# A change to a kernel

A Trainium2 kernel in Tile for eight cores. Each change is traced through the code before it is run; then its result is given, and at the end why.

## The inputs

From the reference program:

~~~python
D_MODEL = 1024
BATCH = 1
SEQ = 256
DEPTH = 2
PLE_DIM = 256
EPS = 1e-6
N_ATTN_HEADS = 8
N_BUCKETS = 32
MAX_DISTANCE = 128
SC_WIDTH = D_MODEL // 2
CONV_WIDTH = 3
SWA_HEADS = N_ATTN_HEADS
SWA_KV_HEADS = 2
SWA_HEAD_DIM = (D_MODEL // 2) // SWA_HEADS
SWA_WINDOW = 128
SWA_BLOCK = 128
SWA_Q_WIDTH = SWA_HEADS * SWA_HEAD_DIM
SWA_KV_WIDTH = SWA_KV_HEADS * SWA_HEAD_DIM
D_IN_EVEN = 3 * SC_WIDTH + SWA_Q_WIDTH + 2 * SWA_KV_WIDTH
MOBA_HEADS = N_ATTN_HEADS
MOBA_HEAD_DIM = D_MODEL // MOBA_HEADS
MOBA_BLOCK = 256
MOBA_TOPK = 3
MOBA_Q_CHUNK = 32
D_FF = ((8 * D_MODEL // 3 + 127) // 128) * 128
N_EXPERTS = 8
TOP_K = 2
D_FF_EXPERT = 7 * D_MODEL // 2
N_EVEN = (DEPTH + 1) // 2
N_ODD = DEPTH // 2
kernel_name = "hybrid_conv_swa_moba_moe_trunk"
_drawn_inputs = setup_float32
def setup_float32(seed: int = 0) -> dict:
    key = jax.random.key(0)
    ks = iter(jax.random.split(key, 40))
    f32 = jnp.float32
    def dense(shape, fan_in):
        return jax.random.normal(next(ks), shape, f32) * (fan_in ** -0.5)
    def gain(shape):
        return 1.0 + 0.05 * jax.random.normal(next(ks), shape, f32)
    return {
        "x": jax.random.normal(next(ks), (BATCH, SEQ, D_MODEL), f32),
        "p": jax.random.normal(next(ks), (DEPTH, BATCH, SEQ, PLE_DIM), f32),
        "rel_bias": 0.5 * jax.random.normal(next(ks), (N_BUCKETS, N_ATTN_HEADS), f32),
        "final_norm": gain((D_MODEL,)),
        "e_norm_mix": gain((N_EVEN, D_MODEL)),
        "e_w_in": dense((N_EVEN, D_MODEL, D_IN_EVEN), D_MODEL),
        "e_conv_w": dense((N_EVEN, CONV_WIDTH, SC_WIDTH), CONV_WIDTH),
        "e_sinks": 0.5 * jax.random.normal(next(ks), (N_EVEN, SWA_HEADS), f32),
        "e_w_out": dense((N_EVEN, SC_WIDTH + SWA_Q_WIDTH, D_MODEL), SC_WIDTH + SWA_Q_WIDTH),
        "e_norm_ffn": gain((N_EVEN, D_MODEL)),
        "e_ffn_gate": dense((N_EVEN, D_MODEL, D_FF), D_MODEL),
        "e_ffn_up": dense((N_EVEN, D_MODEL, D_FF), D_MODEL),
        "e_ffn_down": dense((N_EVEN, D_FF, D_MODEL), D_FF),
        "e_norm_ple": gain((N_EVEN, D_MODEL)),
        "e_ple_gate": dense((N_EVEN, D_MODEL, D_MODEL), D_MODEL),
        "e_ple_proj": dense((N_EVEN, PLE_DIM, D_MODEL), PLE_DIM),
        "o_norm_mix": gain((N_ODD, D_MODEL)),
        "o_w_qkv": dense((N_ODD, D_MODEL, 3 * D_MODEL), D_MODEL),
        "o_w_o": dense((N_ODD, D_MODEL, D_MODEL), D_MODEL),
        "o_norm_ffn": gain((N_ODD, D_MODEL)),
        "o_router": dense((N_ODD, D_MODEL, N_EXPERTS), D_MODEL),
        "o_exp_gate": dense((N_ODD, N_EXPERTS, D_MODEL, D_FF_EXPERT), D_MODEL),
        "o_exp_up": dense((N_ODD, N_EXPERTS, D_MODEL, D_FF_EXPERT), D_MODEL),
        "o_exp_down": dense((N_ODD, N_EXPERTS, D_FF_EXPERT, D_MODEL), D_FF_EXPERT),
        "o_norm_ple": gain((N_ODD, D_MODEL)),
        "o_ple_gate": dense((N_ODD, D_MODEL, D_MODEL), D_MODEL),
        "o_ple_proj": dense((N_ODD, PLE_DIM, D_MODEL), PLE_DIM),
    }
def setup_float32(seed=0):
    import zlib
    import numpy as np
    out = dict(_drawn_inputs(seed))
    spreads = {}
    factors = {'e_sinks': 4.742, 'o_norm_ple': 66.872, 'e_norm_ple': 3.262, 'o_norm_mix': 2.96}
    for name, (base, spread) in spreads.items():
        noise = np.random.default_rng([zlib.crc32(name.encode()), seed]).standard_normal(out[name].shape)
        drawn = base * np.exp(spread * noise) if base else spread * noise
        out[name] = jnp.asarray(drawn.astype(out[name].dtype))
    for name, factor in factors.items():
        out[name] = (out[name] * factor).astype(out[name].dtype)
    return out
def setup_inputs():
    return {k: jnp.asarray(v).astype(jnp.bfloat16) for k, v in setup_float32(0).items()}
~~~

## The kernel

This version passes the check below.

~~~python
import math
import numpy as np
import concourse.bass as bass
from concourse import mybir
BF = mybir.dt.bfloat16
F32 = mybir.dt.float32
FH = mybir.dt.float16
U32 = mybir.dt.uint32
I32 = mybir.dt.int32
ACTF = mybir.ActivationFunctionType
ALU = mybir.AluOpType
AX = mybir.AxisListType
C8 = ("core_a", "core_b", "hbm")
G8 = [list(range(8))]
NEG = -1.0e30
EPS = 1e-6
def input_shard_spec():
    return {
        "e_ffn_gate": (None, None, C8),
        "e_ffn_up": (None, None, C8),
        "e_ffn_down": (None, C8, None),
        "o_w_o": (None, C8, None),
        "o_exp_gate": (None, C8, None, None),
        "o_exp_up": (None, C8, None, None),
        "o_exp_down": (None, C8, None, None),
    }
def _bucket(d):
    d = np.maximum(d, 0).astype(np.int32)
    me = 16
    sc = np.log(np.maximum(d, me).astype(np.float32) / np.float32(me)) / np.float32(math.log(128 / me))
    large = np.minimum(me + (sc * np.float32(32 - me)).astype(np.int32), 31)
    return np.where(d < me, d, large)
def _consts():
    import ml_dtypes
    bf = ml_dtypes.bfloat16
    p = np.arange(128)
    ident = np.eye(128)
    anti = np.eye(128)[::-1]
    upper = (p[:, None] <= p[None, :]).astype(np.float64)
    iota = np.broadcast_to(np.arange(1, 257)[None, :], (128, 256))
    pack = np.concatenate([ident, anti, upper, np.ones((128, 128)), iota], axis=1).astype(bf)
    gm = ((p[:, None] % 32) == (p[None, :] % 32)).astype(np.float32) / 1024.0
    x = np.arange(384)
    d = 255 - x
    oh = np.zeros((33, 768))
    for i, hi in enumerate((128, 256)):
        ok = (d >= 0) & (d < hi)
        b = np.where(ok, _bucket(d), 32)
        oh[b, i * 384 + x] = 1.0
    return pack, gm, oh.astype(bf)
def kernel(tc, ins, outs):
    nc = tc.nc
    out = outs[0]
    CAP = 96
    pack_np, gm_np, oh_np = _consts()
    pack_d = nc.inline_tensor(pack_np, name="c_pack")
    gm_d = nc.inline_tensor(gm_np, name="c_gm")
    oh_d = nc.inline_tensor(oh_np, name="c_oh")
    V, S, T, GP, SY = nc.vector, nc.scalar, nc.tensor, nc.gpsimd, nc.sync
    def allgather(dst, src, pat, **sizes):
        with tc.collective(replica_groups=G8, shared_outs=[dst], sems=1) as cc:
            (r,) = cc.sems
            inc = cc.remote_dma_broadcast_einops(dst, src, remote_sem=r, repeat=pat, sizes=sizes or None)
            cc.wait_inc(r, inc, acquire=[dst])
    def reduce_exchange(dst, src):
        with tc.collective(replica_groups=G8, shared_outs=[dst[:]], sems=1) as cc:
            (r,) = cc.sems
            inc = 0
            for g in range(2):
                inc += cc.remote_dma_broadcast_einops(dst[64 * g:64 * g + 64], src[:, 4 * g:4 * g + 4, :], remote_sem=r, rearrange="R (S p) m f -> S (m p) R f")
            cc.wait_inc(r, inc, acquire=[dst[:]])
    KB8 = 8192
    with tc.manual_schedule(engines={mybir.EngineType.SP, mybir.EngineType.Activation, mybir.EngineType.PE, mybir.EngineType.DVE}), tc.sbuf_pool(name="W", bufs=1) as wpool, tc.sbuf_pool(name="P", bufs=1) as pool, tc.psum_pool(name="PS", bufs=2) as psp:
        _n = [0]
        regions = {"M": [6 * KB8, 99008], "F": [99008, 118272], "E": [118272, 138752], "Q": [138752, 21 * KB8], "G": [0, 3 * KB8]}
        def wtile(shape, dt, off, name):
            _n[0] += 1
            return wpool.tile(shape, dt, name=name + str(_n[0]), offset=off)
        def ra(region, shape, dt=BF, name="e"):
            n = int(np.prod(shape[1:])) * (4 if dt == F32 else 2)
            n = (n + 31) // 32 * 32
            r = regions[region]
            assert r[0] + n <= r[1], (region, name, r, n)
            off = r[0]
            r[0] += n
            return wtile(shape, dt, off, name)
        def sb(shape, dt=BF, name=None, tag=None, bufs=1):
            _n[0] += 1
            nm = (name or "t") + str(_n[0])
            return pool.tile(shape, dt, name=nm, tag=tag or nm, bufs=bufs)
        def wk(name="wk"):
            return sb([128, 256], F32, name=name, tag="wk", bufs=3)
        def tiny(shape, dt=F32, name="ty"):
            return sb(shape, dt, name=name, tag="tiny%d" % (int(np.prod(shape[1:]))), bufs=8)
        def xlt(name="xl"):
            return sb([128, 256], FH, name=name, tag="xl", bufs=3)
        def xch(name, dt=FH):
            return sb([128, 8, 256], dt, name=name, tag="xch", bufs=2)
        def snd(name):
            return sb([128, 8, 256], FH, name=name, tag="snd", bufs=1)
        def hnew():
            return sb([128, 256], F32, name="h", tag="h", bufs=2)
        def psA(shape, dt=F32):
            return psp.tile(shape, dt, tag="A", bufs=4, name="psA")
        def psB(shape, dt=F32):
            return psp.tile(shape, dt, tag="B", bufs=1, name="psB")
        def psC(shape, dt=F32):
            return psp.tile(shape, dt, tag="C", bufs=2, name="psC")
        dum = sb([128, 512], name="dum")
        V.memset(dum[:], 0.0)
        dps = psp.tile([128, 512], F32, tag="D", bufs=1, name="psD")
        def warm(n, w=512):
            for _ in range(n):
                T.matmul(dps[:, 0:w], dum[:, 0:128], dum[:, 0:w], start=True, stop=True)
        wg, wu, wd = [None] * 7, [None] * 7, [None] * 7
        pack = sb([128, 768], name="pack")
        gm = sb([128, 128], F32, name="gm")
        ident, anti, upper, ones = (pack[:, i * 128:(i + 1) * 128] for i in range(4))
        iota = pack[:, 512:768]
        epsc = sb([128, 1], F32, name="epsc")
        V.memset(epsc[:], EPS)
        def rmsL(h, gain, dst, sq_dve=False):
            sq = wk()
            ss = tiny([128, 1])
            if sq_dve:
                V.scalar_tensor_tensor(out=sq[:], in0=h[:], scalar=1.0, in1=h[:], op0=ALU.mult, op1=ALU.mult, accum_out=ss[:])
            else:
                S.activation(out=sq[:], in_=h[:], func=ACTF.Square, accum_out=ss[:])
            ps = psC([128, 1])
            warm(3)
            T.matmul(ps[:], gm[:], ss[:], start=True, stop=True)
            warm(3)
            rs = tiny([128, 1])
            S.activation(out=rs[:], in_=ps[:], func=ACTF.Ln, bias=epsc[:])
            S.activation(out=rs[:], in_=rs[:], func=ACTF.Exp, scale=-0.5)
            V.scalar_tensor_tensor(out=dst[:, 0:128], in0=h[:, 0:128], scalar=rs[:], in1=gain[:, 0:128], op0=ALU.mult, op1=ALU.mult)
            return V.scalar_tensor_tensor(out=dst[:, 128:256], in0=h[:, 128:256], scalar=rs[:], in1=gain[:, 128:256], op0=ALU.mult, op1=ALU.mult)
        def transL(xn, dst, vec_only=False):
            for s in range(2):
                ps = psC([128, 128], FH)
                T.transpose(ps[:], xn[:, s * 128:(s + 1) * 128], id16[:])
                i = (S.copy if s == 0 and not vec_only else V.tensor_copy)(out=dst[:, s * 128:(s + 1) * 128], in_=ps[:])
            return i
        def sumL(recv, h_old):
            ps = psA([128, 256])
            for r in range(8):
                T.matmul(ps[:], ident, recv[:, r, :], start=(r == 0), stop=(r == 7))
            h = hnew()
            i = V.tensor_tensor(out=h[:], in0=ps[:], in1=h_old[:], op=ALU.add)
            return h, i
        def agview(ag):
            return ag[:].rearrange("p r (s j t u) -> p s j t r u", s=2, j=4, t=2)
        def send_partial(lhs_list, rhs_list, send):
            sv = send[:].rearrange("p (j t) f -> p t j f", t=2)
            n = len(lhs_list)
            regs = [(t, hf, psA([128, 512])) for hf in range(2) for t in (1, 0)]
            for i in range(n - 1):
                for t, hf, ps in regs:
                    T.matmul(ps[:], lhs_list[i](t), rhs_list[i][:, hf * 512:(hf + 1) * 512], start=(i == 0), stop=False)
            for t, hf, ps in regs:
                T.matmul(ps[:], lhs_list[n - 1](t), rhs_list[n - 1][:, hf * 512:(hf + 1) * 512], start=(n == 1), stop=True)
                eng = V.tensor_copy if t == 1 else S.copy
                i_ = eng(out=sv[:, t, 2 * hf:2 * hf + 2, :], in_=ps[:].rearrange("p (j f) -> p j f", j=2))
            return i_
        def att_bias(H, ncol):
            L = []
            for t in (1, 0):
                lo = 128 if t == 0 else 0
                w, nk = ncol - lo, 256 - lo
                ps = psA([128, 260])
                T.matmul(ps[:, 0:w], anti, H[:, lo:ncol], start=True, stop=False)
                L.append((t, w, nk, ps))
            return L
        def att_logits(L, qT, kT):
            for t, w, nk, ps in L:
                T.matmul(ps[:, 0:nk], qT[:, t * 128:(t + 1) * 128], kT[:, 0:nk], start=False, stop=True)
            return L
        def attention(L, vtok, opart, hd, dst, mid=None, late=None):
            PT = sb([128, 3, 128], FH, name="PT", tag="PT")
            pst = psC([128, 3, 128], FH)
            pes, pbs = [], []
            nms = []
            for t, w, nk, ps in L:
                nm = tiny([128, 1])
                V.tensor_reduce(out=nm[:], in_=ps[:, 0:w], axis=AX.X, op=ALU.max, negate=True)
                nms.append(nm)
            for (t, w, nk, ps), nm in zip(L, nms):
                pe = sb([128, 260], FH, name="pe", tag="pe", bufs=2)
                sm = tiny([128, 1])
                S.activation(out=pe[:, 0:w], in_=ps[:, 0:w], func=ACTF.Exp, bias=nm[:], accum_out=sm[:])
                pes.append((pe, sm))
            m = mid() if mid is not None else None
            warm(3)
            for (t, w, nk, ps), (pe, sm) in zip(L, pes):
                rc = tiny([128, 1])
                V.reciprocal(rc[:], sm[:])
                pb = sb([128, 256], FH, name="pb", tag="pb", bufs=2)
                V.tensor_scalar(out=pb[:, 0:nk], in0=pe[:, 0:nk], scalar1=rc[:], scalar2=None, op0=ALU.mult)
                for b in range(nk // 128):
                    T.transpose(pst[:, t + b, :], pb[:, b * 128:(b + 1) * 128], id16[:])
                if t == 1:
                    S.copy(out=PT[:, 1:3, :], in_=pst[:, 1:3, :])
                else:
                    V.tensor_copy(out=PT[:, 0, :], in_=pst[:, 0, :])
            if late is not None:
                late(m)
            po = psA([128, 256])
            sl = slice(opart, opart + hd)
            T.matmul(po[sl, 128:256], vtok[:, 0, :], PT[:, 1, :], start=True, stop=False)
            T.matmul(po[sl, 128:256], vtok[:, 1, :], PT[:, 2, :], start=False, stop=True)
            V.tensor_copy(out=dst[sl, 128:256], in_=po[sl, 128:256])
            T.matmul(po[sl, 0:128], vtok[:, 0, :], PT[:, 0, :], start=True, stop=True)
            S.copy(out=dst[sl, 0:128], in_=po[sl, 0:128])
        def ple(xnT, wgt, pple, h):
            ps = psA([128, 256])
            for j in range(4):
                for jj in range(4):
                    for s in range(2):
                        k = 2 * jj + s
                        T.matmul(ps[32 * j:32 * j + 32, :], xnT[:, s * 128 + jj * 32:s * 128 + jj * 32 + 32], wgt[:, k, j * 256:(j + 1) * 256],
                                 start=(k == 0), stop=(k == 7), tile_position=(0, 32 * j))
            th = wk()
            S.activation(out=th[:], in_=ps[:], func=ACTF.Tanh, scale=0.5)
            S.preload_act_table_set("natural_log_exp_and_others")
            g1 = wk()
            V.scalar_tensor_tensor(out=g1[:], in0=th[:], scalar=1.0, in1=pple[:], op0=ALU.add, op1=ALU.mult)
            h2 = hnew()
            i = V.tensor_tensor(out=h2[:], in0=g1[:], in1=h[:], op=ALU.add)
            return h2, i
        def gate(dma, on):
            if on is not None:
                tc.add_manual_dep(dma.ins, on.ins.name, mybir.DependencyInfo(mybir.DependencyClass.Sync, mybir.DependencyReason.DATA), reason="pace")
        def gainL(name, reg=None, late=False):
            g = ra(reg, [128, 256], name="gain") if reg else sb([128, 256], name="gain")
            src = (ins[name] if name == "final_norm" else ins[name][0])
            base = src[0:1]
            (SY if late else GP).dma_start(out=g[:], in_=bass.AP(tensor=base.tensor, offset=base.offset, ap=[[256, 4], [0, 32], [1, 256]]))
            return g
        def pple_load(i, pown, gpid):
            psrc = ins["p"][i, 0].rearrange("(t r u) f -> r t u f", t=2, r=8)
            GP.dma_start(out=pown[:], in_=psrc[bass.ds(gpid, 1)].squeeze(0))
        def pple_of(pown, wproj):
            ps = psC([128, 2, 32], BF)
            for k in range(2):
                T.transpose(ps[:, k, :], pown[:, k * 128:(k + 1) * 128], ident[0:32, 0:32])
            pT = sb([128, 2, 32], name="pT", tag="pT")
            V.tensor_copy(pT[:], ps[:])
            pp = psA([128, 256])
            for j in range(4):
                for k in range(2):
                    T.matmul(pp[32 * j:32 * j + 32, :], pT[:, k, :], wproj[:, k, j * 256:(j + 1) * 256], start=(k == 0), stop=(k == 1), tile_position=(0, 32 * j))
            r = sb([128, 256], F32, name="pple")
            S.activation(out=r[:], in_=pp[:], func=ACTF.Copy, scale=0.5)
            return r
        queue = []
        def issue(n, on=None):
            for _ in range(min(n, len(queue))):
                gate(queue.pop(0)(), on)
                on = None
        def qdma(out_, in_):
            queue.append(lambda: SY.dma_start(out=out_, in_=in_))
        def qchunk(lst, c, unit, kind):
            def mk(hf):
                def go():
                    if lst[c] is None:
                        lst[c] = wtile([128, 8, 512], BF, unit * KB8, "w" + kind)
                    if kind == "d":
                        i0 = c * 8 + 4 * hf
                        h_, b0 = i0 // 28, i0 % 28
                        src = ins["o_exp_down"][0, 0].rearrange("(b p) d -> p b d", p=128)[:, b0:b0 + 4, h_ * 512:h_ * 512 + 512]
                        return SY.dma_start(out=lst[c][:, 4 * hf:4 * hf + 4, :], in_=src)
                    nm = "o_exp_gate" if kind == "g" else "o_exp_up"
                    src = ins[nm][0, 0].rearrange("(k p) f -> p k f", p=128)[:, 4 * hf:4 * hf + 4, c * 512:(c + 1) * 512]
                    return SY.dma_start(out=lst[c][:, 4 * hf:4 * hf + 4, :], in_=src)
                return go
            queue.extend([mk(0), mk(1)])
        send = snd("send")
        if True:
            x = ra("M", [128, 2, 1024], name="x")
            xr = ins["x"][0].rearrange("(t p) d -> p t d", p=128)
            S.dma_start(out=x[:, 0, :], in_=xr[:, 0, :])
            SY.dma_start(out=x[:, 1, :], in_=xr[:, 1, :])
            S.dma_start(out=pack[:, 0:256], in_=pack_d[:, 0:256])
            gm1 = ra("M", [1, 1024], name="gm1")
            S.dma_start(out=gm1[:], in_=ins["e_norm_mix"][0:1, :])
            oh = ra("M", [33, 768], name="oh")
            S.dma_start(out=oh[:], in_=oh_d[:, :])
            S.preload_act_table_set("natural_log_exp_and_others")
            pid = SY.partition_id()
            gpid = GP.partition_id()
            rb = ra("M", [33, 2], name="rb")
            V.memset(rb[:], NEG)
            SY.dma_start(out=rb[0:32, 0:1], in_=ins["rel_bias"][:, bass.ds(pid, 1)])
            gsb = ra("M", [1, 768], name="gsb")
            one1 = sb([1, 128], name="one1")
            V.memset(one1[:], 1.0)
            id16 = sb([128, 128], FH, name="id16")
            V.tensor_copy(id16[:], ident)
            warm(8)
            gps = []
            for hh in range(2):
                gp_ = psA([128, 512])
                T.matmul(gp_[:], one1[:], gm1[:, hh * 512:(hh + 1) * 512], start=True, stop=True)
                gps.append(gp_)
            pgs = []
            for i in range(2):
                pg = psC([1, 384])
                T.matmul(pg[:], rb[:, 0:1], oh[:, i * 384:(i + 1) * 384], start=True, stop=True)
                pgs.append(pg)
            wz = ra("M", [128, 8, 6, 64], name="wz")
            win = ins["e_w_in"][0].rearrange("(k p) c -> p k c", p=128)
            kvo = (pid // 4) * 64
            for i, o in ((1, 1536 + pid * 64), (0, pid * 64), (3, 2048 + kvo), (2, 512 + pid * 64), (5, 2176 + kvo), (4, 1024 + pid * 64)):
                SY.dma_start(out=wz[:, :, i, :], in_=win[:, :, bass.ds(o, 64)])
            GP.dma_start(out=gm[:], in_=gm_d[:, :])
            GP.dma_start(out=pack[:, 256:768], in_=pack_d[:, 256:768])
            Hs = ra("M", [128, 257], name="Hs")
            Hm = ra("Q", [128, 256], name="Hm")
            SY.dma_start(out=Hs[:, 256:257], in_=ins["e_sinks"][0:1, bass.ds(pid, 1)].broadcast_to([128, 1]))
            cw = ra("M", [64, 3], name="cw")
            SY.dma_start(out=cw[:], in_=ins["e_conv_w"][0, :, bass.ds(pid * 64, 64)].rearrange("w c -> c w"))
            cwf = ra("M", [64, 3], F32, name="cwf")
            dcw = ra("M", [64, 3, 64], name="dcw")
            x0 = ra("M", [128, 256], name="x0")
            xsrc = ins["x"][0].rearrange("(t r u) (j f) -> r j t u f", t=2, r=8, j=4)
            for j in range(4):
                GP.dma_start(out=x0[32 * j:32 * j + 32, :], in_=xsrc[bass.ds(gpid, 1), j].squeeze(0))
            g_ffn0 = gainL("e_norm_ffn", reg="Q")
            g_ple0 = gainL("e_norm_ple", reg="Q")
            pown0 = sb([32, 256], name="pown")
            pown1 = sb([32, 256], name="pown")
            pple_load(0, pown0, gpid)
            pple_load(1, pown1, gpid)
            g_mix1 = gainL("o_norm_mix", reg="Q")
            g_ffn1 = gainL("o_norm_ffn")
            wr = sb([128, 8, 8], name="wr")
            GP.dma_start(out=wr[:], in_=ins["o_router"][0].rearrange("(k p) e -> p k e", p=128))
            wout = ra("M", [128, 1024], name="wout")
            for hf in range(2):
                SY.dma_start(out=wout[64 * hf:64 * hf + 64, :], in_=ins["e_w_out"][0, bass.ds(pid * 64 + 512 * hf, 64), :])
            wfg = ra("F", [128, 8, 352], name="wfg")
            wfu = ra("F", [128, 8, 352], name="wfu")
            SY.dma_start(out=wfg[:], in_=ins["e_ffn_gate"][0].rearrange("(k p) c -> p k c", p=128))
            wfd = ra("F", [128, 3, 1024], name="wfd")
            qdma(wfd[:, 0:2, :], ins["e_ffn_down"][0, 0:256, :].rearrange("(b p) d -> p b d", p=128))
            qdma(wfd[0:96, 2, :], ins["e_ffn_down"][0, 256:352, :])
            wpg = ra("E", [128, 8, 1024], name="wpg")
            wpp = ra("E", [128, 2, 1024], name="wpp")
            qdma(wpp[:], ins["e_ple_proj"][0].rearrange("(k p) c -> p k c", p=128))
            for i in range(4):
                qdma(wpg[:, 2 * i:2 * i + 2, :], ins["e_ple_gate"][0].rearrange("(k p) c -> p k c", p=128)[:, 2 * i:2 * i + 2, :])
            wqkv = ra("Q", [128, 8, 3, 128], name="wqkv")
            qsrc = ins["o_w_qkv"][0].rearrange("(k p) c -> p k c", p=128)
            for i in range(3):
                qdma(wqkv[:, :, i, :], qsrc[:, :, bass.ds(i * 1024 + pid * 128, 128)])
            wo = ra("Q", [128, 1024], name="wo")
            qdma(wo[:], ins["o_w_o"][0])
            for c in range(7):
                qchunk(wg, c, 2 * c, "g")
                qchunk(wu, c, 2 * c + 1, "u")
            for c in range(7):
                qchunk(wd, c, 14 + c, "d")
            xT = ra("M", [128, 8, 256], FH, name="xT")
            xn = ra("M", [128, 2, 1024], FH, name="xn")
            rss = []
            for t in range(2):
                ss = tiny([128, 1])
                S.activation(out=xn[:, t, :], in_=x[:, t, :], func=ACTF.Square, accum_out=ss[:])
                rs = tiny([128, 1])
                ms = tiny([128, 1])
                S.activation(out=ms[:], in_=ss[:], func=ACTF.Ln, bias=epsc[:], scale=1.0 / 1024)
                S.activation(out=rs[:], in_=ms[:], func=ACTF.Exp, scale=-0.5)
                rss.append(rs)
            warm(1)
            for t in range(2):
                for hh in range(2):
                    V.scalar_tensor_tensor(out=xn[:, t, hh * 512:(hh + 1) * 512], in0=x[:, t, hh * 512:(hh + 1) * 512], scalar=rss[t][:], in1=gps[hh][:], op0=ALU.mult, op1=ALU.mult)
                    ps = psA([128, 4, 128], FH)
                    for kk in range(4):
                        k = hh * 4 + kk
                        T.transpose(ps[:, kk, :], xn[:, t, k * 128:(k + 1) * 128], id16[:])
                    S.copy(out=xT[:, hh * 4:hh * 4 + 4, t * 128:(t + 1) * 128], in_=ps[:])
                    warm(1, 256)
            for i in range(2):
                V.tensor_copy(out=gsb[:, i * 384:(i + 1) * 384], in_=pgs[i][:])
            for i, Ht in enumerate((Hs, Hm)):
                base = gsb[0:1, i * 384:i * 384 + 1]
                (GP if i else SY).dma_start(out=Ht[:, 0:256], in_=bass.AP(tensor=base.tensor, offset=base.offset, ap=[list(base.ap[0]), [1, 128], [1, 256]]))
            SY.dma_start(out=wfu[:], in_=ins["e_ffn_up"][0].rearrange("(k p) c -> p k c", p=128))
            issue(4)
            V.tensor_copy(out=cwf[:], in_=cw[:])
            for i in range(3):
                V.tensor_scalar(out=dcw[:, i, :], in0=ident[0:64, 0:64], scalar1=cwf[:, i:i + 1], scalar2=None, op0=ALU.mult)
            zq = psA([128, 256])
            zk = psA([128, 256])
            zu = psA([128, 256])
            zv = psB([128, 2, 64])
            qT = ra("M", [128, 256], FH, name="qT")
            kT = ra("M", [128, 256], FH, name="kT")
            vt = ra("M", [128, 2, 64], FH, name="vt")
            mixT = ra("M", [128, 256], FH, name="mixT")
            cs = ra("M", [64, 256], F32, name="cs")
            bs = ra("M", [64, 256], F32, name="bs")
            cu = ra("M", [64, 256], FH, name="cu")
            for pz, i0 in ((zq, 0), (zk, 2)):
                for k in range(8):
                    T.matmul(pz[:], wz[:, k, i0:i0 + 2, :], xT[:, k, :], start=(k == 0), stop=(k == 7))
            for k in range(8):
                T.matmul(zu[0:64, :], wz[:, k, 4, :], xT[:, k, :], start=(k == 0), stop=(k == 7))
            S.activation(out=qT[64:128, :], in_=zq[64:128, :], func=ACTF.Copy, scale=0.125)
            S.copy(out=bs[:], in_=zq[0:64, :])
            V.tensor_copy(out=kT[64:128, :], in_=zk[64:128, :])
            S.copy(out=cs[:], in_=zk[0:64, :])
            Lg = att_logits(att_bias(Hs, 257), qT[64:128, :], kT[64:128, :])
            for t in range(2):
                for k in range(8):
                    T.matmul(zv[:, t, :], xT[:, k, t * 128:(t + 1) * 128], wz[:, k, 5, :], start=(k == 0), stop=(k == 7))
            def conv():
                V.tensor_tensor(out=cu[:], in0=zu[0:64, :], in1=cs[:], op=ALU.mult)
                V.tensor_copy(out=vt[:], in_=zv[:])
                yc = psA([64, 256])
                for i in range(3):
                    d = i
                    T.matmul(yc[:, d:256], dcw[:, 2 - i, :], cu[:, 0:256 - d], start=(i == 0), stop=(i == 2))
                return yc
            def conv_out(yc):
                V.tensor_tensor(out=mixT[0:64, :], in0=yc[:], in1=bs[:], op=ALU.mult)
            attention(Lg, vt, 64, 64, mixT, mid=conv, late=conv_out)
            si = send_partial([lambda t: mixT[:, t * 128:(t + 1) * 128]], [wout], send)
            issue(3, si)
            warm(6)
            recv = xch("recv")
            reduce_exchange(recv, send)
            h, hi = sumL(recv, x0)
            xl = xlt()
            rmsL(h, g_ffn0, xl)
            xlT = xlt()
            ti = transL(xl, xlT)
            issue(8, ti)
            warm(7)
            ag = xch("ag")
            allgather(ag[:], xlT[:], "R p c -> S p R c")
            av = agview(ag)
            act = ra("F", [128, 3, 256], FH, name="act")
            S.preload_act_table_set("silu_and_others")
            for b in range(3):
                m = 128 if b < 2 else 96
                ps = (psA if b < 2 else psB)([128, 2, 256])
                for g, w in ((0, wfg), (1, wfu)):
                    for k in range(8):
                        T.matmul(ps[0:m, g, :], w[:, k, b * 128:b * 128 + m], av[:, k % 2, k // 2], start=(k == 0), stop=(k == 7))
                th = wk()
                S.activation(out=th[0:m], in_=ps[0:m, 0, :], func=ACTF.Silu)
                ai = V.tensor_tensor(out=act[0:m, b, :], in0=th[0:m], in1=ps[0:m, 1, :], op=ALU.mult)
            S.preload_act_table_set("natural_log_exp_and_others")
            mk = lambda b, m: (lambda t: act[0:m, b, t * 128:(t + 1) * 128])
            send2 = snd("send2")
            si = send_partial([mk(0, 128), mk(1, 128), mk(2, 96)], [wfd[:, 0, :], wfd[:, 1, :], wfd[0:96, 2, :]], send2)
            issue(6, si)
            warm(7)
            recv2 = xch("recv2")
            reduce_exchange(recv2, send2)
            pple0 = pple_of(pown0, wpp)
            h, hi = sumL(recv2, h)
            xl = xlt()
            rmsL(h, g_ple0, xl)
            S.preload_act_table_set("silu_and_others")
            xlT = xlt()
            transL(xl, xlT, vec_only=True)
            h, hi = ple(xlT, wpg, pple0, h)
            xl = xlt()
            rmsL(h, g_mix1, xl, sq_dve=True)
            xlT = xlt()
            ti = transL(xl, xlT)
            issue(6, ti)
            Lg = att_bias(Hm, 256)
            warm(6)
            ag2 = xch("ag2")
            allgather(ag2[:], xlT[:], "R p c -> S p R c")
            av = agview(ag2)
            pq = psA([128, 256])
            pk = psA([128, 256])
            pv = psC([128, 256])
            qT = ra("Q", [128, 256], FH, name="qT")
            kT = ra("Q", [128, 256], FH, name="kT")
            vt = ra("Q", [128, 2, 128], FH, name="vt")
            vT = ra("Q", [128, 256], FH, name="vT")
            for pz, i in ((pq, 0), (pk, 1), (pv, 2)):
                for k in range(8):
                    T.matmul(pz[:], wqkv[:, k, i, :], av[:, k % 2, k // 2], start=(k == 0), stop=(k == 7))
                if i == 0:
                    S.activation(out=qT[:], in_=pq[:], func=ACTF.Copy, scale=128 ** -0.5)
                elif i == 1:
                    V.tensor_copy(out=kT[:], in_=pk[:])
                else:
                    S.copy(out=vT[:], in_=pv[:])
            att_logits(Lg, qT, kT)
            pvt = psB([128, 2, 128], FH)
            def vtrans():
                for t in range(2):
                    T.transpose(pvt[:, t, :], vT[:, t * 128:(t + 1) * 128], id16[:])
                V.tensor_copy(out=vt[:], in_=pvt[:])
            cT = ra("Q", [128, 256], FH, name="cT")
            attention(Lg, vt, 0, 128, cT, mid=vtrans)
            send3 = snd("send3")
            si = send_partial([lambda t: cT[:, t * 128:(t + 1) * 128]], [wo], send3)
            issue(3, si)
            warm(7)
            recv3 = xch("recv3")
            reduce_exchange(recv3, send3)
            h, hi = sumL(recv3, h)
        if True:
            xl = xlt()
            ni = rmsL(h, g_ffn1, xl)
            issue(1, ni)
            xa = xch("xa")
            gc = sb([128, 2], F32, name="gc")
            with tc.collective(replica_groups=G8, shared_outs=[xa[:], gc[:]], sems=2) as cc:
                inc0 = cc.remote_dma_broadcast_einops(xa[:], xl[:], remote_sem=cc.sems[0], repeat="R (m p) f -> S (R p) m f", sizes={"p": 16})
                xlT = xlt()
                transL(xl, xlT)
                pl_ = psC([32, 8])
                for k in range(8):
                    o = (k % 2) * 128 + (k // 2) * 32
                    T.matmul(pl_[:], xlT[:, o:o + 32], wr[:, k, :], start=(k == 0), stop=(k == 7))
                    top = sb([32, 8], F32, name="top")
                V.max(out=top[:], in_=pl_[:])
                e21 = sb([32, 1], F32, name="e21")
                S.activation(out=e21[:], in_=top[:, 0:1], func=ACTF.Exp, scale=-1.0, bias=top[:, 1:2])
                idx = sb([32, 8], U32, name="idx")
                V.max_index(out=idx[:], in_max=top[:], in_values=pl_[:])
                idf = sb([32, 2], F32, name="idf")
                V.tensor_scalar(out=idf[:], in0=idx[:, 0:2], scalar1=1.0, scalar2=None, op0=ALU.add)
                den = sb([32, 1], F32, name="den")
                V.tensor_scalar(out=den[:], in0=e21[:], scalar1=1.0, scalar2=None, op0=ALU.add)
                ga = sb([32, 8], F32, name="ga")
                V.tensor_scalar(out=ga[:], in0=iota[0:32, 0:8], scalar1=idf[:, 0:1], scalar2=None, op0=ALU.is_equal)
                gb = sb([32, 8], F32, name="gb")
                V.tensor_scalar(out=gb[:], in0=iota[0:32, 0:8], scalar1=idf[:, 1:2], scalar2=e21[:], op0=ALU.is_equal, op1=ALU.mult)
                gw = sb([32, 1], F32, name="gw")
                V.reciprocal(gw[:], den[:])
                gab = sb([32, 8], F32, name="gab")
                V.tensor_tensor(out=gab[:], in0=ga[:], in1=gb[:], op=ALU.add)
                gt = sb([32, 8], F32, name="gt")
                gti = V.tensor_scalar(out=gt[:], in0=gab[:], scalar1=gw[:], scalar2=None, op0=ALU.mult)
                warm(11)
                issue(100, gti)
                g_ple1 = gainL("o_norm_ple", late=True)
                g_fin = gainL("final_norm", late=True)
                inc1 = cc.remote_dma_broadcast_einops(gc[:], gt[:], remote_sem=cc.sems[1], rearrange="R (t p) S -> S (R p) t", sizes={"t": 2})
                cc.wait_inc(cc.sems[0], inc0, acquire=[xa[:]])
                cc.wait_inc(cc.sems[1], inc1, acquire=[gc[:]])
            S.preload_act_table_set("silu_and_others")
            maskb = sb([128, 2], name="maskb")
            V.tensor_scalar(out=maskb[:], in0=gc[:], scalar1=0.0, scalar2=None, op0=ALU.is_gt)
            pp = psC([128, 2])
            T.matmul(pp[:], upper, maskb[:], start=True, stop=False)
            T.matmul(pp[:, 1:2], ones, maskb[:, 0:1], start=False, stop=True)
            pcnt = psC([128, 1])
            for t in range(2):
                T.matmul(pcnt[:], ones, maskb[:, t:t + 1], start=(t == 0), stop=(t == 1))
            mask = sb([128, 2], F32, name="mask")
            V.tensor_copy(mask[:], maskb[:])
            pos = sb([128, 2], F32, name="pos")
            V.tensor_copy(pos[:], pp[:])
            warm(3)
            xe2 = sb([128, 8, 64], FH, name="xe2")
            sel = sb([128, 2, CAP], FH, name="sel")
            selg = sb([128, 2, CAP], FH, name="selg")
            for t in range(2):
                V.tensor_scalar(out=sel[:, t, :], in0=iota[:, 0:CAP], scalar1=pos[:, t:t + 1], scalar2=mask[:, t:t + 1], op0=ALU.is_equal, op1=ALU.mult)
            xe = sb([128, 8, CAP], FH, name="xe")
            for kk in range(2):
                ps = psA([128, 4, CAP])
                for k4 in range(4):
                    k = kk * 4 + k4
                    for t in range(2):
                        T.matmul(ps[:, k4, :], xa[:, (k // 2) * 2 + t, (k % 2) * 128:(k % 2) * 128 + 128], sel[:, t, :], start=(t == 0), stop=(t == 1))
                (V.tensor_copy if kk else S.copy)(out=xe[:, kk * 4:kk * 4 + 4, :], in_=ps[:])
            sgT = sb([128, 2, 128], FH, name="sgT")
            ovf = sb([1, 1], F32, name="ovf")
            V.tensor_scalar(out=ovf[:], in0=pcnt[0:1, :], scalar1=CAP + 0.5, scalar2=None, op0=ALU.is_gt)
            ovs = sb([1, 8], F32, name="ovs")
            def scatter_sel():
                for t in range(2):
                    V.tensor_scalar(out=selg[:, t, :], in0=iota[:, 0:CAP], scalar1=pos[:, t:t + 1], scalar2=gc[:, t:t + 1], op0=ALU.is_equal, op1=ALU.mult)
                pst = psC([128, 2, 128], FH)
                for t in range(2):
                    T.transpose(pst[0:CAP, t, :], selg[:, t, :], id16[:])
                V.tensor_copy(sgT[0:CAP], pst[0:CAP])
            actm = sb([128, 28, CAP], FH, name="actm", tag="actm")
            for b in range(14):
                pg = psA([128, 2, CAP])
                pu = psA([128, 2, CAP])
                for pz, w in ((pg, wg), (pu, wu)):
                    for i in range(2):
                        f0 = (b * 2 + i) * 128
                        for k in range(8):
                            T.matmul(pz[:, i, :], w[f0 // 512][:, k, f0 % 512:f0 % 512 + 128], xe[:, k, :], start=(k == 0), stop=(k == 7))
                th = sb([128, 2, CAP], F32, name="thm", tag="wk", bufs=3)
                S.activation(out=th[:], in_=pg[:], func=ACTF.Silu)
                if b == 3:
                    scatter_sel()
                V.tensor_tensor(out=actm[:, b * 2:b * 2 + 2, :], in0=th[:], in1=pu[:], op=ALU.mult)
            wpp = ra("G", [128, 2, 1024], name="wpp")
            wpg = ra("G", [128, 8, 1024], name="wpg")
            qdma(wpp[:], ins["o_ple_proj"][0].rearrange("(k p) c -> p k c", p=128))
            for i in range(4):
                qdma(wpg[:, 2 * i:2 * i + 2, :], ins["o_ple_gate"][0].rearrange("(k p) c -> p k c", p=128)[:, 2 * i:2 * i + 2, :])
            issue(3)
            ysb = ra("G", [128, 1024], FH, name="ysb")
            yT = ra("G", [128, 8, CAP], FH, name="yT")
            send4 = snd("send4")
            recv4 = xch("recv4")
            sv4 = send4[:].rearrange("p (j t) f -> p t j f", t=2)
            def y_turn(g, yps):
                (V.tensor_copy if g else S.copy)(out=yT[:, 4 * g:4 * g + 4, :], in_=yps[:])
            def y_trans(g):
                pty = psC([128, 4, 128], FH)
                for m in range(4):
                    T.transpose(pty[0:CAP, m, :], yT[:, g * 4 + m, :], id16[:])
                pf = pty[0:CAP].rearrange("p m f -> p (m f)")
                o = g * 512
                V.tensor_copy(out=ysb[0:CAP, o:o + 256], in_=pf[:, 0:256])
                S.copy(out=ysb[0:CAP, o + 256:o + 512], in_=pf[:, 256:512])
            def y_scatter(g):
                o = g * 512
                for t in (1, 0):
                    ps = psA([128, 512])
                    T.matmul(ps[:], sgT[0:CAP, t, :], ysb[0:CAP, o:o + 512], start=True, stop=True)
                    i_ = (V.tensor_copy if t == 1 else S.copy)(out=sv4[:, t, 2 * g:2 * g + 2, :], in_=ps[:].rearrange("p (j f) -> p j f", j=2))
                return i_
            with tc.collective(replica_groups=G8, shared_outs=[recv4[:], ovs[:]], sems=2) as cc:
                inc = 0
                incf = cc.remote_dma_broadcast_einops(ovs[:], ovf[:], remote_sem=cc.sems[1], repeat="R p f -> S p (R f)")
                for g in range(2):
                    yps = psA([128, 4, CAP])
                    for b in range(28):
                        if g == 1 and b == 3:
                            y_trans(0)
                        if g == 1 and b == 7:
                            y_scatter(0)
                            inc += cc.remote_dma_broadcast_einops(recv4[0:64], send4[:, 0:4, :], remote_sem=cc.sems[0], rearrange="R (S p) m f -> S (m p) R f")
                        i = g * 28 + b
                        for m in range(4):
                            T.matmul(yps[:, m, :], wd[i // 8][:, i % 8, m * 128:(m + 1) * 128], actm[:, b, :], start=(b == 0 and m == 0), stop=(b == 27 and m == 3))
                    y_turn(g, yps)
                y_trans(1)
                warm(1)
                si = y_scatter(1)
                S.preload_act_table_set("natural_log_exp_and_others")
                issue(10, si)
                inc += cc.remote_dma_broadcast_einops(recv4[64:128], send4[:, 4:8, :], remote_sem=cc.sems[0], rearrange="R (S p) m f -> S (m p) R f")
                cc.wait_inc(cc.sems[0], inc, acquire=[recv4[:]])
                cc.wait_inc(cc.sems[1], incf, acquire=[ovs[:]])
            warm(7)
            pple1 = pple_of(pown1, wpp)
            hm, hi = sumL(recv4, h)
            fin = sb([128, 28 * CAP], BF, name="fin", tag="actm")
            fin = fin[:, 0:2048].rearrange("p (m f) -> p m f", m=8)
            def finish(wpg):
                xl = xlt()
                rmsL(hm, g_ple1, xl)
                S.preload_act_table_set("silu_and_others")
                xlT = xlt()
                transL(xl, xlT, vec_only=True)
                h, hi = ple(xlT, wpg, pple1, hm)
                xl = sb([128, 256], BF, name="xfin", tag="xl", bufs=3)
                rmsL(h, g_fin, xl, sq_dve=True)
                with tc.collective(replica_groups=G8, shared_outs=[fin], sems=2) as cc:
                    for g in range(2):
                        inc = cc.remote_dma_broadcast_einops(fin[:, 4 * g:4 * g + 4, :], xl[64 * g:64 * g + 64, :], remote_sem=cc.sems[g], repeat="R (m p) f -> S (R p) m f", sizes={"p": 16})
                    for g in range(2):
                        cc.wait_inc(cc.sems[g], inc, acquire=[fin[:, 4 * g:4 * g + 4, :]])
            def spill():
                lost = [None, None, None]
                for i, (nm, c) in enumerate((("o_exp_gate", 0), ("o_exp_up", 0), ("o_exp_gate", 1))):
                    lost[i] = wtile([128, 8, 512], BF, i * KB8, "wl")
                    SY.dma_start(out=lost[i][:], in_=ins[nm][0, 0].rearrange("(k p) f -> p k f", p=128)[:, :, c * 512:(c + 1) * 512])
                lg, lu = [lost[0], lost[2]] + wg[2:], [lost[1]] + wu[1:]
                V.memset(send4[:], 0.0)
                cuts = [(CAP, 64), (CAP + 64, 64), (CAP + 128, 128 - CAP)]
                xs = [xe[:, :, 0:64], xe2[:], xe[:, :, 64:192 - CAP]]
                px = [tiny([128, 2]) for _ in cuts]
                for (o, n), x_, p_ in zip(cuts, xs, px):
                    V.tensor_scalar(out=p_[:], in0=pos[:], scalar1=float(-o), scalar2=None, op0=ALU.add)
                    for t in range(2):
                        V.tensor_scalar(out=sel[:, t, 0:n], in0=iota[:, 0:n], scalar1=p_[:, t:t + 1], scalar2=mask[:, t:t + 1], op0=ALU.is_equal, op1=ALU.mult)
                    for k in range(8):
                        ps = psA([128, 64])
                        for t in range(2):
                            T.matmul(ps[:, 0:n], xa[:, (k // 2) * 2 + t, (k % 2) * 128:(k % 2) * 128 + 128], sel[:, t, 0:n], start=(t == 0), stop=(t == 1))
                        V.tensor_copy(x_[:, k, :], ps[:, 0:n])
                act2 = xch("act2")
                for (o, n), x_, p_ in zip(cuts, xs, px):
                    sgx = sb([128, 3, 128], FH, name="sgx", tag="PT")
                    psx = psC([128, 2, 128], FH)
                    for t in range(2):
                        V.tensor_scalar(out=selg[:, t, 0:n], in0=iota[:, 0:n], scalar1=p_[:, t:t + 1], scalar2=gc[:, t:t + 1], op0=ALU.is_equal, op1=ALU.mult)
                        T.transpose(psx[0:n, t, :], selg[:, t, 0:n], id16[:])
                    V.tensor_copy(sgx[0:n, 0:2, :], psx[0:n])
                    ax = act2[:].rearrange("p a b -> p (a b)")[:, 0:28 * n].rearrange("p (b c) -> p b c", c=n)
                    for f in range(28):
                        pgu = psA([128, 2, 64])
                        for g, w in ((0, lg), (1, lu)):
                            for k in range(8):
                                T.matmul(pgu[:, g, 0:n], w[f // 4][:, k, (f % 4) * 128:(f % 4) * 128 + 128], x_[:, k, :], start=(k == 0), stop=(k == 7))
                        thx = sb([128, 64], F32, name="thx", tag="wk", bufs=3)
                        S.activation(out=thx[:, 0:n], in_=pgu[:, 0, 0:n], func=ACTF.Silu)
                        V.tensor_tensor(out=ax[:, f, :], in0=thx[:, 0:n], in1=pgu[:, 1, 0:n], op=ALU.mult)
                    for g in range(2):
                        ps = psA([128, 512])
                        for b in range(28):
                            i = g * 28 + b
                            T.matmul(ps[0:n, :], ax[:, b, :], wd[i // 8][:, i % 8, :], start=(b == 0), stop=(b == 27))
                        yx = sb([128, 512], FH, name="yx", tag="wk", bufs=3)
                        V.tensor_copy(yx[0:n, :], ps[0:n, :])
                        for t in range(2):
                            ps2 = psA([128, 512])
                            T.matmul(ps2[:], sgx[0:n, t, :], yx[0:n, :], start=True, stop=True)
                            d = sv4[:, t, 2 * g:2 * g + 2, :]
                            V.tensor_tensor(out=d, in0=ps2[:].rearrange("p (j f) -> p j f", j=2), in1=d, op=ALU.add)
                recv5 = xch("recv5")
                reduce_exchange(recv5, send4)
                ps = psA([128, 256])
                for r in range(8):
                    T.matmul(ps[:], ident, recv5[:, r, :], start=(r == 0), stop=(r == 7))
                V.tensor_tensor(out=hm[:], in0=ps[:], in1=hm[:], op=ALU.add)
                wpg2 = wtile([128, 8, 1024], BF, KB8, "wpg")
                SY.dma_start(out=wpg2[:], in_=ins["o_ple_gate"][0].rearrange("(k p) c -> p k c", p=128))
                finish(wpg2)
            finish(wpg)
            flag = sb([1, 1], I32, name="flag")
            V.tensor_reduce(out=flag[:], in_=ovs[:], axis=AX.X, op=ALU.max)
            over = nc.values_load(flag[0:1, 0:1], min_val=0, max_val=1)
            with tc.If(over > 0):
                spill()
            ov = out[0].rearrange("(t p) (j f) -> p j t f", t=2, j=4)
            for g in range(2):
                for t in range(2):
                    SY.dma_start(out=ov[:, 2 * g:2 * g + 2, t, :], in_=fin[:, 4 * g:4 * g + 4, :].rearrange("p (j t) f -> p j t f", t=2)[:, :, t, :])
~~~

## The check

Each version is built for the chip and then run in the instruction-level simulator with its race detector on. The run must end, and the outputs must be finite and agree with the reference within bounds. A version can fail by a data race, a semaphore race, a deadlock, NaN or inf, wrong values, a read of memory that it has not written, or a refusal by the build. The simulator fills memory that was never written with NaN and refuses most reads of bytes that still belong to an earlier tile. Tile gives a tile its slot at its first write; tiles of one tag take their slots in the order in which the code first writes them, while other ready work may be reordered; a deadlock over slots is found when the kernel is built.

## Change 1, to the kernel above

~~~diff
--- before.py
+++ after.py
@@ -131,8 +131,7 @@
             T.matmul(ps[:], gm[:], ss[:], start=True, stop=True)
             warm(3)
             rs = tiny([128, 1])
-            S.activation(out=rs[:], in_=ps[:], func=ACTF.Ln, bias=epsc[:])
-            S.activation(out=rs[:], in_=rs[:], func=ACTF.Exp, scale=-0.5)
+            GP.tensor_scalar(out=rs[:], in0=ps[:], scalar1=EPS, scalar2=-0.5, op0=ALU.add, op1=ALU.pow)
             V.scalar_tensor_tensor(out=dst[:, 0:128], in0=h[:, 0:128], scalar=rs[:], in1=gain[:, 0:128], op0=ALU.mult, op1=ALU.mult)
             return V.scalar_tensor_tensor(out=dst[:, 128:256], in0=h[:, 128:256], scalar=rs[:], in1=gain[:, 128:256], op0=ALU.mult, op1=ALU.mult)
         def transL(xn, dst, vec_only=False):
@@ -368,8 +367,8 @@
                 S.activation(out=xn[:, t, :], in_=x[:, t, :], func=ACTF.Square, accum_out=ss[:])
                 rs = tiny([128, 1])
                 ms = tiny([128, 1])
-                S.activation(out=ms[:], in_=ss[:], func=ACTF.Ln, bias=epsc[:], scale=1.0 / 1024)
-                S.activation(out=rs[:], in_=ms[:], func=ACTF.Exp, scale=-0.5)
+                V.tensor_scalar(out=ms[:], in0=ss[:], scalar1=1.0 / 1024, scalar2=EPS, op0=ALU.mult, op1=ALU.add)
+                GP.tensor_scalar(out=rs[:], in0=ms[:], scalar1=-0.5, scalar2=None, op0=ALU.pow)
                 rss.append(rs)
             warm(1)
             for t in range(2):
~~~

### Trace

1. The diff, hunk by hunk.
 - Hunk 1, in `rmsL`: the two ScalarE activations (`Ln` with `bias=epsc[:]`, then `Exp` with `scale=-0.5`) go. In their place stands `GP.tensor_scalar(out=rs[:], in0=ps[:], scalar1=EPS, scalar2=-0.5, op0=ALU.add, op1=ALU.pow)`. It touches `ps`, a `[128, 1]` tile of PSUM tag "C", and `rs`, a `[128, 1]` tile of SBUF tag "tiny1".
 - Hunk 2, in the first norm: `Ln` becomes `V.tensor_scalar` from `ss` to `ms` (multiply by 1/1024, add EPS). `Exp` becomes `GP.tensor_scalar` from `ms` to `rs` with `pow`. All three are SBUF tiles of tag "tiny1".

2. Arithmetic of hunk 1. `gm` holds 1/1024 where partitions agree modulo 32, so `ps` is the mean square. The old pair gave exp(-0.5·ln(mean + EPS)). The new line gives (mean + EPS)^(-0.5). The formulas agree, and the mean is non-negative, so the base of the power is at least about 1e-6. No NaN arises from the formula.

3. Arithmetic of hunk 2. `ss` is the row sum of squares over 1024 elements. `ms` = ss/1024 + EPS, then `rs` = ms^(-0.5). The old `Ln` had scale 1/1024 and bias EPS, so this is the same number for t=0 and t=1. `ss` is written by `accum_out=ss[:]` before the read; `ms` is written by the vector line before the GpSimd read. Values close.

4. Operands of hunk 2 by engine and memory. `ss`, `ms` and `rs` come from `tiny`, which calls `sb`, which calls `pool.tile`; `pool` is an `sbuf_pool`. VectorE and GpSimd both reach SBUF. `scalar1` and `scalar2` are immediates. Whether GpSimd accepts `pow` the Trainium skill does not say. This hunk moves only SBUF data.

5. Operands of hunk 1 by engine and memory. Which memory holds `in0`? In `rmsL` the line is `ps = psC([128, 1])`, and `psC` is `psp.tile(shape, dt, tag="C", bufs=2, name="psC")`, where `psp` is `tc.psum_pool(name="PS", bufs=2)`. So `in0` is PSUM, written by `T.matmul(ps[:], gm[:], ss[:], start=True, stop=True)`. `GP` is `nc.gpsimd` by the line `V, S, T, GP, SY = nc.vector, nc.scalar, nc.tensor, nc.gpsimd, nc.sync`; it is an explicit engine, not `nc.any`, so nothing reroutes it. The Trainium skill's PSUM page says that GpSimd has neither read nor write ports into PSUM, and that an operation there with a PSUM operand fails the verifier of the compiler back end. No copy to SBUF stands between the matmul and the new line. The operand is illegal.

6. How often is that line reached? `rmsL` is called unconditionally with `g_ffn0`, `g_ple0`, `g_mix1`, `g_ffn1` and, in `finish`, `g_ple1` and `g_fin`. The first call follows the first `sumL`. Each traces the same GpSimd read of a "C" bank. No runtime condition has to hold for the first call; the Python runs it while the kernel is built.

7. Slots. "tiny1" has `bufs=8`. `rmsL` still takes `ss` then `rs`. In the first norm the tile() calls are `ss, rs, ms` per t, and the first writes are `ss, ms, rs`, the same before and after. Six tiles over the two trips fit in 8 slots. No cycle comes from tags. The "C" tile `ps` keeps one reader in place of one reader.

8. Queue order and waits. `manual_schedule` names SP, Activation, PE and DVE; Pool is not in the set. GpSimd already carries loads such as `gainL` and `pple_load`, and the two new norm instructions join it. In hunk 2 the chain is ScalarE to VectorE to GpSimd to VectorE (`scalar=rss[t][:]`), and Tile derives semaphores from tile accesses. The GpSimd write of `rs` on 128 partitions is read by VectorE, a cross-engine edge. No GpSimd instruction reads partitions that another GpSimd core wrote just before, so the core-to-core hazard does not arise.

9. Activation tables. The remaining `preload_act_table_set("natural_log_exp_and_others")` lines stay, and attention still uses `Exp`. `epsc` stays written and is merely unread. Nothing fails here.

10. Weighing. The formulas, slots and waits hold up. The certain fault is the PSUM operand on GpSimd in `rmsL`, met at construction or verification, before any value is simulated. A secondary doubt is `pow` on GpSimd, which would also be a refusal if it were one. The forecast is that the build refuses the kernel for an operand the hardware cannot reach.

Verdict before the run: the build refuses it (chance of passing: 3 in 100).

### Result

The version was refused by the build.

~~~text
AssertionError: tensor_scalar on nc.gpsimd: op0=pow and op1=bypass must each be one of bypass, add, subtract, mult, max, min, is_equal, is_gt, is_ge, is_le, is_lt, the Pool engine's TENSOR_SCALAR op set (neuron-cc: NCC_IXCG966 "Instruction engine check failed (Pool)"; a bit-vector op pair is a Vector-engine-only form there, NCC_IBIR766). not_equal and the bit-vector ops run on nc.vector.tensor_scalar; divide, pow, mod and abs_max on neither engine's tensor_scalar
~~~

## Why change 1 failed

Another version passed the same check. Against the failing version (the hunks that bear on the fault; 2 others are left out):

~~~diff
--- before.py
+++ after.py
@@ -119,21 +119,21 @@
         iota = pack[:, 512:768]
         epsc = sb([128, 1], F32, name="epsc")
         V.memset(epsc[:], EPS)
-        def rmsL(h, gain, dst, sq_dve=False):
+        def rmsL(h, gain, dst):
             sq = wk()
             ss = tiny([128, 1])
-            if sq_dve:
-                V.scalar_tensor_tensor(out=sq[:], in0=h[:], scalar=1.0, in1=h[:], op0=ALU.mult, op1=ALU.mult, accum_out=ss[:])
-            else:
-                S.activation(out=sq[:], in_=h[:], func=ACTF.Square, accum_out=ss[:])
+            V.scalar_tensor_tensor(out=sq[:], in0=h[:], scalar=1.0, in1=h[:], op0=ALU.mult, op1=ALU.mult, accum_out=ss[:])
             ps = psC([128, 1])
             warm(3)
             T.matmul(ps[:], gm[:], ss[:], start=True, stop=True)
             warm(3)
+            hg = wk()
+            V.tensor_tensor(out=hg[:], in0=h[:], in1=gain[:], op=ALU.mult)
             rs = tiny([128, 1])
-            GP.tensor_scalar(out=rs[:], in0=ps[:], scalar1=EPS, scalar2=-0.5, op0=ALU.add, op1=ALU.pow)
-            V.scalar_tensor_tensor(out=dst[:, 0:128], in0=h[:, 0:128], scalar=rs[:], in1=gain[:, 0:128], op0=ALU.mult, op1=ALU.mult)
-            return V.scalar_tensor_tensor(out=dst[:, 128:256], in0=h[:, 128:256], scalar=rs[:], in1=gain[:, 128:256], op0=ALU.mult, op1=ALU.mult)
+            S.activation(out=rs[:], in_=ps[:], func=ACTF.Ln, bias=epsc[:])
+            S.activation(out=rs[:], in_=rs[:], func=ACTF.Exp, scale=-0.5)
+            S.activation(out=dst[:, 0:128], in_=hg[:, 0:128], func=ACTF.Copy, scale=rs[:])
+            return V.tensor_scalar(out=dst[:, 128:256], in0=hg[:, 128:256], scalar1=rs[:], scalar2=None, op0=ALU.mult)
         def transL(xn, dst, vec_only=False):
             for s in range(2):
                 ps = psC([128, 128], FH)
@@ -367,8 +367,8 @@
                 S.activation(out=xn[:, t, :], in_=x[:, t, :], func=ACTF.Square, accum_out=ss[:])
                 rs = tiny([128, 1])
                 ms = tiny([128, 1])
-                V.tensor_scalar(out=ms[:], in0=ss[:], scalar1=1.0 / 1024, scalar2=EPS, op0=ALU.mult, op1=ALU.add)
-                GP.tensor_scalar(out=rs[:], in0=ms[:], scalar1=-0.5, scalar2=None, op0=ALU.pow)
+                S.activation(out=ms[:], in_=ss[:], func=ACTF.Ln, bias=epsc[:], scale=1.0 / 1024)
+                S.activation(out=rs[:], in_=ms[:], func=ACTF.Exp, scale=-0.5)
                 rss.append(rs)
             warm(1)
             for t in range(2):
~~~

The message reports a GpSimd `tensor_scalar` with op0=pow and op1=bypass. Only one changed line has that pair: `GP.tensor_scalar(out=rs[:], in0=ms[:], scalar1=-0.5, scalar2=None, op0=ALU.pow)`, in the first norm. The line in `rmsL` has op0=add and op1=pow, so it is not the one refused.

The order follows from the code. `rmsL` is only defined near the top of the kernel. The loop that fills `rss` runs before the first `sumL` and the first call of `rmsL`, so the first trip of that loop (t=0) stops the build.

The deciding rule comes from the message: the Pool engine's set for this instruction lacks pow, and pow runs on neither engine's `tensor_scalar`. The operands `ms` and `rs` are SBUF tiles and played no part.

The repair puts `Ln` and `Exp` on ScalarE back in both places. That removes both pow lines and cures the cause. In `rmsL` it also removes the GpSimd read of the PSUM tile `ps`, which the PSUM page rules out; no run shows that refusal (not run). The new `hg` product in `rmsL` has no bearing on the refusal.

On a chip. The build refuses this version, so no program exists and nothing reaches a chip.

The trace in hindsight. The outcome was reached by a wrong leading cause: the PSUM operand in `rmsL`, where the build stopped at pow in the first norm. Step 10 is false in "The certain fault is the PSUM operand on GpSimd in `rmsL`, met at construction or verification": the first-norm loop is traced earlier, and its line was refused for op0=pow with op1=bypass. Step 10's "secondary doubt is `pow` on GpSimd" was the fault itself, and the result settles the question step 4 left open with "Whether GpSimd accepts `pow` the Trainium skill does not say". Steps 5 and 6 found a real breach of the PSUM page, but a later one; the passing version lacks it, since ScalarE reads `ps` there.

To carry over. When a change moves arithmetic to another engine, check each ALU op against that engine's set for that instruction, and check each operand's memory. Rank refusals by where the code is called, since a helper defined first may be traced later.
